# A change to a kernel

A Trainium2 kernel in raw Bass. Each change is traced through the code before it is run; then its result is given, and at the end why.

## The inputs

From the reference program:

~~~python
D_MODEL = 2048
BATCH = 1
SEQ = 256
DEPTH = 2
CHUNK = 64
Q_BLOCK = 128
N_A = DEPTH // 2
N_B = DEPTH - N_A
PLE_DIM = 256
RMS_EPS = 1e-6
NEG_INF = -1e30
SB_HEAD_DIM = 128
SB_HEADS = D_MODEL // SB_HEAD_DIM
SB_WIDTH = SB_HEADS * SB_HEAD_DIM
QK_NOPE_DIM = 128
QK_ROPE_DIM = 64
V_HEAD_DIM = 128
MLA_HEADS = D_MODEL // V_HEAD_DIM
Q_LORA_RANK = D_MODEL // 4
KV_LORA_RANK = D_MODEL // 4
MLA_WIDTH = MLA_HEADS * V_HEAD_DIM
QK_HEAD_DIM = QK_NOPE_DIM + QK_ROPE_DIM
ROPE_THETA = 10000.0
DEPTH_2 = 1
N_META = 16
MIX_WIDTH = D_MODEL
GLA_WIDTH = MIX_WIDTH // 2
POOL_WIDTH = MIX_WIDTH - GLA_WIDTH
GLA_HEADS = 4
GLA_DV = GLA_WIDTH // GLA_HEADS
GLA_DK = GLA_DV // 2
GLA_KW = GLA_HEADS * GLA_DK
GATE_RANK = 16
GATE_TAU = 16.0
POOL_WINDOWS = (2, 4, 8, 16)
POOL_GROUPS = len(POOL_WINDOWS)
POOL_GC = POOL_WIDTH // POOL_GROUPS
D_FF = 4 * D_MODEL
EPS = 1e-6
D_IN = 2 * GLA_KW + 2 * GLA_WIDTH + GATE_RANK + POOL_WIDTH
_drawn_inputs = setup_inputs
def setup_inputs(seed=0):
    out = dict(first_inputs(seed))
    for name, value in second_inputs(seed + 1).items():
        if name != "x":
            out[name + "_2"] = value
    return out
def setup_inputs(seed=0):
    import zlib
    import numpy as np
    out = dict(_drawn_inputs(seed))
    spreads = {}
    factors = {'norm1_w_2': 5.315,
     'gate_b_2': 6.104,
     'gla_norm_w_2': 8.0,
     'norm2_w_2': 14.298,
     'final_norm_w_2': 7.708,
     'pool_scale_2': 3.217}
    for name, (base, spread) in spreads.items():
        noise = np.random.default_rng([zlib.crc32(name.encode()), seed]).standard_normal(out[name].shape)
        drawn = base * np.exp(spread * noise) if base else spread * noise
        out[name] = __import__('jax').numpy.asarray(drawn.astype(out[name].dtype))
    for name, factor in factors.items():
        out[name] = (out[name] * factor).astype(out[name].dtype)
    return out
~~~

## The kernel

This version passes the check below. Parts that the changes do not touch are left out, as marked.

~~~python
from contextlib import ExitStack
import numpy as np
import concourse.bass as bass
from concourse import mybir
F32 = mybir.dt.float32
F32R = mybir.dt.float32r
ALU = mybir.AluOpType
ACT = mybir.ActivationFunctionType
AX = mybir.AxisListType.X
P = 128
SEQ = 256
TT = SEQ // P
D = 2048
KT = D // P
CH = 512
NCH = D // CH
QT = CH // P
EPS = 1e-6
NEG = -1e30
HEADS = 16
HD = 128
ROPE = 64
LORA = 512
LK = LORA // P
QHEAD = HD + ROPE
CHUNK = 64
META = 16
GLA_H = 4
DK = 128
DV = 256
GKW = GLA_H * DK
GRANK = 16
TAU = 16.0
WINDOWS = (2, 4, 8, 16)
PGC = 256
DFF = 4 * D
# ... lines 37 to 45 stand in the diff
LEN = SEQ + META
LPAD = 2 * META + SEQ
RING = 4
FIRST = {1: [2, 3], 2: [4], 3: [5], 4: [6], 5: [7]}
class Stage:
    def __init__(self, name, weight, chunks, units, kt, cols):
        self.name, self.weight, self.chunks, self.units, self.kt, self.cols = name, weight, chunks, units, kt, cols
        self.u0 = self.c0 = 0
def plan():
    deep = KT // 2
    st = [
        Stage("qk", "w_in_a", 8, deep, 2, CH), Stage("v", "w_in_a", 4, deep, 2, CH),
        Stage("g", "w_in_a", 4, deep, 2, CH), Stage("out_a", "w_out_a", 4, deep, 2, CH),
        Stage("ple0", "w_ple_proj", 4, 1, 2, CH), Stage("gate0", "w_ple_gate", 4, deep, 2, CH),
        Stage("ckv", "w_dkv", 2, deep, 2, KVC),
        Stage("cq", "w_in_b", 1, deep, 2, CH), Stage("uk", "w_uk", 8, 1, 4, 2 * HD), Stage("uv", "w_uv", 2, 2, 2, CH),
        Stage("uq", "w_uq", 1, 2, 2, 2 * QHEAD), Stage("uv2", "w_uv", 2, 2, 2, CH), Stage("attb", None, 11, 46, 2, CH),
        Stage("out_b", "w_out_b", 4, deep, 2, CH), Stage("ple1", "w_ple_proj", 4, 1, 2, CH),
        Stage("gate1", "w_ple_gate", 4, deep, 2, CH),
        Stage("q2", "w_in_2", 1, deep, 2, CH), Stage("k2", "w_in_2", 2, 4, 4, PGC), Stage("v2", "w_in_2", 4, 4, 4, PGC),
        Stage("pu", "w_in_2", 4, 4, 4, PGC), Stage("r2", "w_in_2", 2, deep, 2, CH),
        Stage("pool", "pool_w_2", 2, 1, 4, PGC), Stage("out2", "w_out_2", 4, deep, 2, CH),
# ... lines 68 to 72 left out
        s.u0, s.c0 = u, c
# ... lines 74 to 76 left out
def join(*hooks):
    return {u: [f for h in hooks for f in h.get(u, [])] for u in sorted({u for h in hooks for u in h})}
# ... lines 79 to 106 left out
def build(nc, w, const, out):
    S, units = plan()
    table, where = constants()
    ctx = ExitStack()
    with ctx:
# ... lines 112 to 119 left out
        KB = 1024
# ... lines 121 to 136 left out
        bhi = sb("bhi", [P, KT, SEQ], F32R, r1)
        blo = sb("blo", [P, KT, SEQ], F32R, r1 + 16 * KB)
# ... lines 139 to 146 left out
        gcol = sb("gcol", [P, P], F32, region(512))
# ... lines 148 to 157 left out
        mov = sb("mov", [P, TT, P // BLK, QT, BLK], F32, mov_at)
# ... lines 159 to 224 left out
        warm = sb("warm", [P, 2], F32, st_at + 896)
        acc = [[ctx.enter_context(nc.psum_tensor(f"acc{p}{t}", [P, CH], F32)) for t in range(TT)] for p in range(2)]
        tp = [ctx.enter_context(nc.psum_tensor(f"tp{p}", [P, CH], F32)) for p in range(2)]
        xb = [ctx.enter_context(nc.psum_tensor(f"xb{p}", [P, CH], F32)) for p in range(2)]
        def const_of(name, rows=P):
            a, n = where[name]
            return tab[0:rows, a:a + n]
        ident = const_of("ident")
        zeros = mov[:, 0, 0].rearrange("p f b -> p (f b)")
        GC = {"pre0": 0, "pre1": 16, "kv": 32, "norm1": 48, "norm2": 64, "kvl": 80, "ql": 84, "gla": 88, "pool": 90}
        RS = {"pre0": 0, "post": 1, "pre1": 2, "kvl": 3, "ql": 4, "norm1": 5, "norm2": 0, "final": 1, "norm2_sq": 3}
        sems = {}
        def sem(name):
            if name not in sems:
                sems[name] = ctx.enter_context(nc.semaphore(name))
            return sems[name]
        raw_full = [sem(f"raw_full{i}") for i in range(RING)]
        hi_done, lo_done = sem("hi_done"), sem("lo_done")
        unit_used = sem("unit_used")
        evac_act, evac_dve = sem("evac_act"), sem("evac_dve")
# ... lines 245 to 251 stand in the diff
        whole = ("gcol", "norms", "kr", "rsb", "qdec", "kend", "vT", "kvM")
        BATCH, n_all, n_split = {}, 0, 0
        for name, fs in order:
            for f in range(fs) if isinstance(fs, int) else fs:
                BATCH[name, f] = (n_all, n_split)
                n_all += 1
                n_split += 0 if name in whole else 1
        def shape_of(u):
            s = max((s for s in S.values() if s.u0 <= u), key=lambda s: s.u0)
            if s.name == "attb":
                c, k = (u - s.u0) // 6, (u - s.u0) % 6
                return s.kt, 2 * QHEAD if slot_units(c)[k][0] else CH
            return s.kt, s.cols
        def query_parts(slot):
            from_ = raw[:, slot, 0:4 * QHEAD].rearrange("p (k i c) -> p k i c", k=2, i=2)
            to = [a[:, slot, 0:4 * QHEAD].rearrange("p (k c) -> p k c", k=2) for a in (whi, wlo)]
            for part, at in ((slice(0, HD), slice(0, 2 * HD)), (slice(HD, QHEAD), slice(2 * HD, 2 * QHEAD))):
                yield (from_[:, :, :, part], *(a[:, :, at].rearrange("p k (i c) -> p k i c", i=2) for a in to))
        def norm_at(u):
            for name, key in (("ckv", "kv"), ("cq", "pre1")):
# ... lines 272 to 310 left out
        def _(sp):
# ... lines 312 to 355 left out
            for name in ("ple0", "gate0", "ckv", "cq", "uk", "uv", "uq", "uv2"):
# ... lines 357 to 384 left out
            sp.wait_ge(x_done, 16)
# ... lines 386 to 392 left out
            stage("out2")
# ... lines 394 to 403 left out
        def _(pe):
# ... lines 405 to 419 left out
            def operands(name, uu):
                if name == "mixed" and uu >= 4:
                    pe.wait_ge(sem("pool_split"), uu - 3)
                elif (name, uu // 2) in MOVED:
                    pe.wait_ge(sem("split_lo"), MOVED.index((name, uu // 2)) + 1)
# ... lines 425 to 453 left out
            def ready(name, f):
                j = f // 2
                if name == "x0":
                    pe.wait_ge(sem("x_first_in" if f == 0 else f"x_in{j}"), 16)
                elif name in X_DONE:
                    pe.wait_ge(x_done, X_DONE[name] + j + 1)
                elif name == "mixed":
                    evacuated(S["r2"].c0 + j)
                elif name == "x5":
                    pe.wait_ge(evac_dve, S["out2"].c0 + j + 1)
                else:
                    evacuated(S["g"].c0 + j if name == "ogA" else gate_chunk_at(j))
# ... lines 466 to 478 left out
            X_DONE = {"x1": 0, "x2": 4, "x3": 8, "x4": 12}
# ... lines 480 to 492 left out
            turn("x0", 0)
            fill(9)
            turn("x0", 1)
# ... lines 496 to 535 left out
            columns_of(0, need="x0", hooks=join(turns("x0", FIRST), {6 + l: [lambda l=l: turn_p(l)] for l in range(2)}))
# ... lines 537 to 550 left out
            def logits(c):
                if c == 0:
                    pe.wait_ge(sem("tab_in"), 16)
                    pe.wait_ge(tp_done, b[0])
                    pe.wait_ge(sem("qk_scaled"), 8)
# ... lines 556 to 595 left out
            def attention_of(n):
                return {uu: [lambda m=8 * n + uu: attention_part(m)] for uu in range(8)}
            for j in range(1, 4):
                product(S["v"], j, mhi, mlo, hooks=attention_of(j - 1))
            for j in range(4):
                hooks = attention_of(3 + j)
                if j == 3:
                    hooks = join(hooks, {6: [lambda: pe.wait_ge(sem("attA_o"), HEADS // 2)]}, turns("ogA", OG_EARLY))
# ... lines 604 to 607 left out
            def post(layer, y, x1, x2):
# ... lines 609 to 611 left out
                for j in range(4):
                    product(S[f"out_{ab}"], j, bhi, blo, need=y if j == 0 else None, free=gates_out if layer and j == 0 else None, hooks=turns(y, OG_LATE[y]) if j == 0 else {})
                for j in range(4):
                    product(S[f"ple{layer}"], j, phi[:, layer], plo[:, layer])
                    if j % 2:
                        for f in (j - 1, j):
                            turn(x1, f)
                for j in range(4):
                    hooks = {} if j else turns(x1, X1_LATE)
                    if layer and j == 3:
                        hooks = join(hooks, {6: [turn_meta]})
                    product(S[f"gate{layer}"], j, *((ahi, alo) if layer else (bhi, blo)), need=x1 if j == 0 else None, hooks=hooks)
            post(0, "ogA", "x1", "x2")
            product(S["ckv"], 0, ahi, alo, need="x2", hooks=turns("x2", LAST))
            product(S["ckv"], 1, ahi, alo)
            c = S["ckv"].c0
# ... lines 628 to 632 left out
            product(S["cq"], 0, ahi, alo, hooks=join({4: [kv_scaled]}, turns_staged("ckv", {5: [0, 1]}, c + 1, c), {7: [turn_k_rope]}))
            pe.wait_ge(tp_done, BATCH["ckv", 1][0] + 1)
# ... lines 635 to 702 left out
            for c in range(SLOTS):
                more = c + 1 < SLOTS
                for k, (query, uu) in enumerate(slot_units(c)):
# ... lines 706 to 711 left out
                    if not more and k == 2:
                        for f in range(2):
                            turn("ogB", f)
# ... lines 715 to 728 left out
            post(1, "ogB", "x3", "x4")
# ... lines 730 to 740 left out
            def latents():
                pe.wait_ge(tp_done, BATCH["x4", 7][0] + 1)
# ... lines 743 to 814 left out
            product(S["q2"], 0, x4hi, x4lo, need="x4", hooks=join(turns("x4", LAST), {7: [turn_rs]}))
# ... lines 816 to 861 left out
            product(S["r2"], 1, x4hi, x4lo, hooks=join({6: [heads_out]}, turns("mixed", MIXED_EARLY)))
# ... lines 863 to 885 left out
            for j in range(4):
                product(S["out2"], j, ahi, alo, need=None if j else "mixed", hooks={})
            def up(q, j):
# ... lines 889 to 892 left out
                elif j == 0:
                    evacuated(S["out2"].c0 + 2)
                elif j == 1:
                    pe.wait_ge(tp_done, b[0])
                    pe.wait_ge(sem("norm_ssum"), NORMS.index("norm2") + 1)
# ... lines 898 to 900 left out
                    else:
                        evacuated(S["out2"].c0 + 3)
                else:
                    pe.wait_ge(sem("up_z"), 4 * (n - 1))
                for uu in range(s.units):
                    if first_x:
                        for f in LAST.get(uu, []):
                            turn("x5", f)
                        operands("x5", uu)
# ... lines 910 to 958 left out
        def _(act):
            ptr = [0]
            def split_to(target, r=0):
                for u in range(ptr[0], target):
# ... lines 963 to 974 left out
                    else:
                        for k in range(kt):
                            c = slice(k * cols, (k + 1) * cols)
                            m = act.activation(whi[:, u % RING, c], raw[:, u % RING, c], ACT.Copy, scale=gcol[:, g + k:g + k + 1])
                        m.then_inc(hi_done, 1)
                ptr[0] = max(ptr[0], target)
            def along(s, j, hooks={}, r=0):
                for uu in range(s.units):
                    split_to(min(s.u0 + j * s.units + uu + 4, units), r)
                    for hook in hooks.get(uu, []):
                        hook()
            def his(name, dst, gain, plan):
                return {uu: [lambda f=f: hi_batch(name, f, dst, gain) for f in fs] for uu, fs in plan.items()}
            def hi_mixed(f):
# ... lines 989 to 991 left out
                for i in range(2):
                    g = GC["gla"] + i
                    m = act.activation(ahi[:, 2 * f + i, :], src[:, i, :], ACT.Copy, scale=gcol[:, g:g + 1])
# ... lines 995 to 999 left out
            def hi_batch(name, f, dst, gain=None, at=None):
# ... lines 1001 to 1005 left out
                else:
                    for i in range(2):
                        m = act.activation(dst[:, 2 * k + i, :], src[:, i, :], ACT.Copy, scale=gcol[:, gain + 2 * k + i:gain + 2 * k + i + 1])
                m.then_inc(tp_hi, 1)
            def bands_moved(name, c, q, par):
                if q == 0:
                    act.wait_ge(sem("flipped"), FLIPPED.index((name, c)) + 1)
                    if MOVED.index((name, c)):
                        act.wait_ge(sem("split_lo"), MOVED.index((name, c)))
                blocks = stg[:, par].rearrange("p t (f j b) -> p t f j b", f=QT, j=P // BLK)
                for i in range(P // BLK):
                    m = act.activation(mov[q * BLK:(q + 1) * BLK, :, i], blocks[i * BLK:(i + 1) * BLK, :, :, q, :], ACT.Copy)
                m.then_inc(sem("moved"), 1)
            def hi_moved(name, c, dst, gain=None):
                act.wait_ge(sem("moved"), P // BLK * (MOVED.index((name, c)) + 1))
                src = mov[:, :].rearrange("p t i f b -> p f (t i) b")
                to = dst[:, QT * c:QT * (c + 1), :].rearrange("p f (i b) -> p f i b", b=BLK)
                if gain is None:
                    m = act.activation(to, src, ACT.Copy)
                else:
                    for k in range(QT):
                        g = gain + QT * c + k
                        m = act.activation(to[:, k], src[:, k], ACT.Copy, scale=gcol[:, g:g + 1])
                m.then_inc(sem("split_hi"), 1)
# ... lines 1030 to 1038 left out
            def sqrt_of(norm, n=TT, width=D):
                act.wait_ge(sem("norm_ssum"), NORMS.index(norm) + 1)
# ... lines 1041 to 1047 left out
            for f in range(3):
                hi_batch("x0", f, mhi, GC["pre0"])
# ... lines 1050 to 1058 left out
            for uu in range(1, s.units):
                if uu < 6:
                    hi_batch("x0", uu + 2, mhi, GC["pre0"])
# ... lines 1062 to 1071 left out
            def qk_chunk(q, i=None):
                r = 0 if i is None else i * (2 * s.units)
                along(s, q, r=r)
# ... lines 1075 to 1109 left out
            def attention_of(n):
                def part(m):
                    c, r = m // 6, m % 6
                    if r == 1 and c < HEADS // 2:
                        if c:
                            act.wait_ge(sem("attA_lo"), c)
                        softplus_abs(c)
                    if r == 2 and 1 <= c <= HEADS // 2:
                        weights(c - 1)
                    if r == 2 and c < HEADS // 2:
                        softplus_exp(c)
                    if r == 3 and c < HEADS // 2:
                        softplus_log(c)
                    if r == 4 and c < HEADS // 2:
                        softplus_hi(c)
                return {uu: [lambda m=8 * n + uu: part(m)] for uu in range(8)}
# ... lines 1126 to 1130 left out
            for j in range(4):
                along(s, j, attention_of(j - 1) if j else {})
# ... lines 1133 to 1139 left out
            for j in range(4):
                along(s, j, join(attention_of(3 + j), his("ogA", bhi, None, OG_EARLY) if j == 3 else {}))
                ended(s, j)
                if j >= 2:
                    act.wait_ge(evac_dve, s.c0 + j - 1)
                silu_out(acc[(s.c0 + j) % 2], (s.c0 + j) % 2, "pre0")
            def meta_in():
                act.wait_ge(sem("meta_in"), 16)
                for i in range(4):
                    n = sq[0]
                    sq[0] += 1
                    act.wait_ge(sem("squares"), n - 1)
                    act.activation(xb[n % 2][0:META, 0:CH], metax[0:META, i * CH:(i + 1) * CH], ACT.Square,
                                   accum_out=ssqM[0:META, i:i + 1]).then_inc(sem("squares"), 1)
                act.wait_ge(sem("meta_scaled"), 1)
                act.activation(lhi[:, :, 0:META], scaledM[:, :, :], ACT.Copy).then_inc(tp_hi, 1)
                act.wait_ge(sem("latents_in"), 32)
                act.activation(gwT[:, :, 0:GRANK], graw[:, :, :], ACT.Copy).then_inc(sem("latents_hi"), 1)
            def meta_root():
                act.wait_ge(sem("metan_ssum"), 1)
                act.activation(rootM[0:META, :], ssumM[0:META, :], ACT.Sqrt, scale=1.0 / D, bias=eps[0:META, 0:1]).then_inc(sem("metan_root"), 1)
            def og_hi(y):
                hooks = {}
# ... lines 1163 to 1169 stand in the diff
                for j in range(4):
                    p = (s.c0 + j) % 2
                    along(s, j, join(his(y, bhi, None, OG_LATE[y]), og_hi(y)) if j == 0 else {})
                    ended(s, j)
                    act.wait_ge(sem("squares"), sq[0])
                    if j:
                        act.wait_ge(evac_act, s.c0 + j)
                    act.activation(xb[0][:, 0:CH], acc[p][0][:, :], ACT.Square, accum_out=ssq[:, 0, j:j + 1]).then_inc(sem("post_squared"), 1)
                    act.wait_ge(sem("post_gained"), 4 * layer + j + 1)
                    act.activation(xb[1][:, 0:CH], acc[p][1][:, :], ACT.Square, accum_out=ssq[:, 1, j:j + 1]).then_inc(evac_act, 1)
                    if j == 2:
                        act.activation(root[:, TT:TT + 1], eps_col, ACT.Sqrt).then_inc(sem("sqrt_ready"), 1)
                act.wait_ge(sem("sqrt_ready"), layer + 1)
                act.wait_ge(evac_act, s.c0 + 4)
                sqrt_of(f"post{layer}")
                s = S[f"ple{layer}"]
                for j in range(4):
                    p = (s.c0 + j) % 2
                    split_to(s.u0 + j + 4)
                    if j % 2:
                        for f in (j - 1, j):
                            hi_batch(x1, f, ahi if layer else bhi)
# ... lines 1192 to 1196 left out
                for j in range(4):
                    c, p = s.c0 + j, (s.c0 + j) % 2
                    def last_squares(j=j):
                        act.wait_ge(x_done, 8 * layer + 4 + j)
                        squares(norms, j - 1, x)
                    hooks = join({4: [last_squares]}, {6: [lambda j=j: hi_moved(x2, j - 1, x4hi if layer else ahi, gain)]}) if j else join(his(x1, ahi if layer else bhi, None, X1_LATE), {q: [lambda q=q: bands_moved(x1, 3, q, 1)] for q in range(2)},
                                                                    {3: [lambda: hi_moved(x1, 3, ahi if layer else bhi)]})
                    along(s, j, join(hooks, {6: [meta_in], 7: [meta_root]}) if layer and j == 3 else hooks)
# ... lines 1205 to 1208 left out
            def x_norm(layer, norms, junk=None):
                act.wait_ge(x_done, 8 * layer + 8)
                squares(norms, 3, x, junk)
                sqrt_of(norms)
            post(0, "ogA", "x1", "x2", None, "pre1")
# ... lines 1214 to 1218 left out
            s = S["ckv"]
            p = s.c0 % 2
            along(s, 0, join(his("x2", ahi, None, LAST), {5: [lambda: x_norm(0, "pre1")]}))
# ... lines 1222 to 1224 left out
            along(s, 1)
# ... lines 1226 to 1233 left out
            along(s, 0, his("ckv", kvhi, GC["kvl"], {5: [0, 1]}))
# ... lines 1235 to 1238 left out
            for j in range(s.chunks):
# ... lines 1240 to 1243 left out
                along(s, j)
# ... lines 1245 to 1247 left out
            def values_out(name, j, at, hooks={}):
                s = S[name]
                along(s, j, hooks)
# ... lines 1251 to 1276 left out
            along(S["uq"], 0)
# ... lines 1278 to 1282 left out
            for c in range(SLOTS):
                for query, uu in slot_units(c):
# ... lines 1285 to 1292 left out
                    if c == SLOTS - 1 and uu % 4 == 2:
                        for f in range(2):
                            hi_batch("ogB", f, bhi)
# ... lines 1296 to 1311 left out
            post(1, "ogB", "x3", "x4", GC["norm1"], "norm1")
# ... lines 1313 to 1316 left out
            along(s, 0, join(his("x4", x4hi, GC["norm1"], LAST), {5: [queries_norm]}))
# ... lines 1318 to 1349 left out
            def columns(name, j, dst, hooks={}):
                s = S[name]
                along(s, j, hooks)
# ... lines 1353 to 1380 left out
            for j in range(2):
                p = (s.c0 + j) % 2
                along(s, j, join({0: [lambda: hi_pooled(3)]}, his_mixed(MIXED_EARLY)) if j else
# ... lines 1384 to 1389 left out
            for j in range(2):
                c = s.c0 + j
                split_to(s.u0 + j + 1 + 3)
                for g in range(2):
# ... lines 1394 to 1397 left out
                    for i in range(2):
                        n = GC["pool"] + 4 * j + 2 * g + i
                        m = act.activation(zP[j][:, 2 * g + i, :], pool_bank(j, g)[i][:, SEQ:], ACT.Copy, scale=gcol[:, n:n + 1])
# ... lines 1401 to 1415 left out
            s = S["out2"]
            for j in range(4):
# ... lines 1418 to 1420 left out
                along(s, j, join({4: [last_squares]}, {6: [lambda j=j: hi_moved("x5", j - 1, x5hi, GC["norm2"])]}) if j else {2 * i + g: [lambda i=i, g=g: hi_pool(i, g)] for i in range(2) for g in range(2)})
                added(s, j)
            def x5_norm():
                act.wait_ge(evac_dve, S["out2"].c0 + 4)
                squares("norm2", 3, x, acc[(S["out2"].c0 + 3) % 2][0])
# ... lines 1426 to 1432 left out
            for q in range(DFF // D):
                s = S[f"up{q}"]
                for j in range(4):
                    if j:
                        hooks = up_his(4 * q + j - 1)
                    else:
                        hooks = {} if q else join(his("x5", x5hi, GC["norm2"], LAST), {4: [x5_norm]})
# ... lines 1440 to 1442 left out
                    along(s, j, hooks)
# ... lines 1444 to 1453 left out
                for j in range(4):
                    along(s, j, {} if j else up_his(4 * q + 3))
# ... lines 1456 to 1472 left out
        def _(dve):
            ptr = [0]
            def split_to(target, r=0):
                for u in range(ptr[0], target):
# ... lines 1477 to 1487 left out
                    else:
                        for k in range(kt):
                            c = slice(k * cols, (k + 1) * cols)
                            m = dve.scalar_tensor_tensor(out=wlo[:, u % RING, c], in0=raw[:, u % RING, c], scalar=gcol[:, g + k:g + k + 1],
# ... lines 1492 to 1494 left out
            def along(s, j, hooks={}, r=0, ahead={}):
                for uu in range(s.units):
                    for hook in ahead.get(uu, []):
                        hook()
                    split_to(min(s.u0 + j * s.units + uu + 4, units), r)
                    for hook in hooks.get(uu, []):
                        hook()
            def los(name, hi, lo, gain, plan):
                return {uu: [lambda f=f: lo_batch(name, f, hi, lo, gain) for f in fs] for uu, fs in plan.items()}
            def copies(name, dst, plan):
                return {uu: [lambda f=f: copy_batch(name, f, dst[:, 2 * f:2 * f + 2, :]) for f in fs] for uu, fs in plan.items()}
            def ended(s, j, r=0):
                dve.wait_ge(unit_used, s.u0 + (j + 1) * s.units + r)
            def bank(n):
                return tp[n % 2][:, :].rearrange("p (i t) -> p i t", i=2)
            def lo_batch(name, f, hi, lo, gain=None):
                n, k = BATCH[name, f]
                dve.wait_ge(tp_hi, k + 1)
                tiles = slice(2 * f, 2 * f + 2)
                if gain is None:
                    m = dve.tensor_tensor(lo[:, tiles, :], bank(n), hi[:, tiles, :].bitcast(F32), ALU.subtract)
                else:
                    for i in range(2):
                        g = gain(f, i) if callable(gain) else gain + 2 * f + i
                        m = dve.scalar_tensor_tensor(out=lo[:, 2 * f + i, :], in0=bank(n)[:, i, :], scalar=gcol[:, g:g + 1],
                                                     in1=hi[:, 2 * f + i, :].bitcast(F32), op0=ALU.mult, op1=ALU.subtract)
                m.then_inc(tp_done, 1)
            def flipped(src, c, par):
                for t in range(TT):
                    m = dve.transpose(stg[:, par, t, :], src[:, t, c * CH:(c + 1) * CH])
# ... lines 1525 to 1532 stand in the diff
                m.then_inc(sem("moved"), 1)
            def moves(name, c):
                return {1 + q: [lambda q=q: blocks_turned(name, c, q)] for q in range(P // BLK)}
            def lo_moved(name, c, hi, lo, gain=None):
                dve.wait_ge(sem("split_hi"), MOVED.index((name, c)) + 1)
                src = mov[:, :].rearrange("p t i f b -> p f (t i) b")
                from_hi, to = (a[:, QT * c:QT * (c + 1), :].rearrange("p f (i b) -> p f i b", b=BLK) for a in (hi, lo))
                if gain is None:
                    m = dve.tensor_tensor(to, src, from_hi.bitcast(F32), ALU.subtract)
                else:
                    for k in range(QT):
                        g = gain + QT * c + k
                        m = dve.scalar_tensor_tensor(out=to[:, k], in0=src[:, k], scalar=gcol[:, g:g + 1], in1=from_hi[:, k].bitcast(F32),
                                                     op0=ALU.mult, op1=ALU.subtract)
                m.then_inc(sem("split_lo"), 1)
            def copy_batch(name, f, dst, r=0):
                n = BATCH[name, f][0]
                dve.wait_ge(tp_full, n + 1 + r)
                dve.tensor_copy(dst, bank(n)).then_inc(tp_done, 1)
            def scaled(dst, src, norm, t):
# ... lines 1553 to 1556 left out
            def inverse_root(norm):
                dve.wait_ge(sem("norm_root"), NORMS.index(norm) + 1)
# ... lines 1559 to 1566 left out
            def norms_out(name, a, b_):
                n = BATCH[name, 0][0]
                dve.wait_ge(tp_full, n + 1)
                dve.tensor_copy(gcol[:, a:b_], tp[n % 2][:, a:b_]).then_inc(tp_done, 1)
            norms_out("gcol", 0, 16)
            dve.wait_ge(tp_done, 1)
            for f in range(3):
                lo_batch("x0", f, mhi, mlo, GC["pre0"])
# ... lines 1575 to 1582 left out
            for uu in range(1, s.units):
                if uu < 6:
                    lo_batch("x0", uu + 2, mhi, mlo, GC["pre0"])
                else:
                    n, k = BATCH["p", uu - 6]
                    dve.wait_ge(tp_hi, k + 1)
                    dve.tensor_tensor(plo[:, uu - 6], bank(n), phi[:, uu - 6].bitcast(F32), ALU.subtract).then_inc(tp_done, 1)
                split_to(s.u0 + uu + 3)
            norm_of("pre0")
            dve.wait_ge(sem("pre0_rs"), 1)
            s = S["qk"]
            tiles = [[acc[0][0], acc[0][1], acc[1][0], acc[1][1]], [xb[0], xb[1], tp[0], tp[1]]]
            dve.wait_ge(sem("ident_in"), 16)
            for t in range(TT):
                m = scaled(diagA[:, t, :], ident, "pre0", t)
            m.then_inc(sem("pre0_diag"), 1)
            def qk_scaled(q, i=None):
                dve.wait_ge(evac_dve, q + 1 if i is None else q + 1 + i * 2)
                at = QT * q if i is None else QT * q + i * 8
                dve.tensor_tensor(qkT[:, bass.ds(at, QT), :], qkT[:, bass.ds(at, QT), :], rsA[:, None, :].to_broadcast((P, QT, SEQ)),
                                  ALU.mult).then_inc(sem("qk_scaled"), 1)
            def rs_row_out():
                dve.wait_ge(sem("rsA_full"), 1)
                dve.tensor_copy(rsA[:, :], acc[0][0][:, 0:SEQ]).then_inc(sem("rsA_out"), 1)
                dve.wait_ge(sem("rsA_out"), 1)
# ... lines 1608 to 1614 stand in the diff
                    at = QT * q + ct if i is None else QT * q + ct + i * 8
                    row = qkT[:, bass.ds(at, 1), :]
                    m = dve.tensor_tensor(row, row, tiles[q % 2][ct][:, 0:SEQ].rearrange("p (o t) -> p o t", o=1), ALU.add)
                m.then_inc(evac_dve, 1)
            qk_chunk(0)
            qk_chunk(1)
            with dve.Fori(0, 3) as i:
                first = ptr[0]
                for q in (2, 3):
                    qk_chunk(q, i)
            ptr[0] = first + 3 * 2 * s.units
            def scores_out_a(c):
                dve.wait_ge(sem("attA_logits"), c + 1)
                dve.wait_ge(sem("tab_in"), 16)
                if c >= 2:
                    dve.wait_ge(sem("attA_out"), c - 1)
                for i in range(2):
                    dve.scalar_tensor_tensor(out=zA[:, c % 2, i, :], in0=xb[i][:, 0:3 * P], scalar=HD ** -0.5, in1=const_of("strict_neg"),
                                             op0=ALU.mult, op1=ALU.add).then_inc(sem("attA_z"), 1)
            def softplus(c):
                dve.wait_ge(sem("attA_t"), 3 * (c + 1))
# ... lines 1636 to 1650 left out
            def attention_of(n):
                def part(m):
                    c, r = m // 6, m % 6
                    if r == 0 and 2 <= c <= HEADS // 2:
                        outputs_out(c - 2)
                    if r == 0 and c < HEADS // 2:
                        scores_out_a(c)
                    if r == 2 and 1 <= c <= HEADS // 2:
                        less_sums(c - 1)
                    if r == 4 and c < HEADS // 2:
                        softplus_lo(c)
                    if r == 4 and c == HEADS // 2:
                        outputs_out(c - 1)
                return {uu: [lambda m=8 * n + uu: part(m)] for uu in range(8)}
            def softplus_of(n):
                return {uu: [lambda c=(8 * n + uu) // 6: softplus(c)] for uu in range(8) if (8 * n + uu) % 6 == 4 and (8 * n + uu) // 6 < HEADS // 2}
            s = S["v"]
            for j in range(4):
                along(s, j, ahead=softplus_of(j - 1) if j else {}, hooks=attention_of(j - 1) if j else {2: [lambda: qk_scaled(7)], 6: [lambda: norms_out("norms", 16, 98)]})
                ended(s, j)
                scaled(vA[:, 1, j * CH:(j + 1) * CH], acc[(s.c0 + j) % 2][1][:, :], "pre0", 1).then_inc(evac_dve, 1)
            def gated(c, p, j, outputs_done, n):
                dve.wait_ge(evac_act, c + 1)
                dve.wait_ge(outputs_done, n)
                cols = slice(j * CH, (j + 1) * CH)
# ... lines 1676 to 1682 stand in the diff
            rsM = rs[0:META, 7, 0:1]
            def meta_in():
                n, k = BATCH["meta", 0]
                dve.wait_ge(tp_full, n + 1)
                dve.tensor_tensor(scaledM[:, :, :], tp[n % 2][:, 0:KT * META].rearrange("p (k m) -> p k m", m=META),
                                  gcol[:, GC["norm1"]:GC["norm1"] + KT][:, :, None].to_broadcast((P, KT, META)), ALU.mult).then_inc(sem("meta_scaled"), 1)
                dve.wait_ge(tp_hi, k + 1)
                dve.tensor_tensor(llo[:, :, 0:META], scaledM[:, :, :], lhi[:, :, 0:META].bitcast(F32), ALU.subtract).then_inc(tp_done, 1)
                dve.wait_ge(sem("latents_hi"), 1)
                dve.tensor_tensor(gwT[:, :, GRANK:], graw[:, :, :], gwT[:, :, 0:GRANK].bitcast(F32), ALU.subtract).then_inc(sem("latents_lo"), 1)
                sq[0] += 4
                dve.wait_ge(sem("squares"), sq[0] + 6)
                dve.tensor_reduce(ssumM[0:META, :], ssqM[0:META, :], AX, ALU.add).then_inc(sem("metan_ssum"), 1)
            def meta_rs():
                dve.wait_ge(sem("metan_root"), 1)
                dve.reciprocal(rsM, rootM[0:META, :]).then_inc(sem("metan_rs"), 1)
            def og_lo(y):
                hooks = {}
# ... lines 1701 to 1707 stand in the diff
                for j in range(4):
                    p = (s.c0 + j) % 2
                    along(s, j, join(los(y, bhi, blo, None, OG_LATE[y]), og_lo(y)) if j == 0 else {})
                    ended(s, j)
                    if j == 0:
                        dve.wait_ge(sem(f"post_in{layer}"), 16)
                    cols = slice(j * CH, (j + 1) * CH)
                    dve.tensor_tensor(nat[:, 1, cols], acc[p][1][:, :], gains[:, cols], ALU.mult).then_inc(sem("post_gained"), 1)
                    dve.wait_ge(sem("post_squared"), 4 * layer + j + 1)
                    dve.tensor_tensor(nat[:, 0, cols], acc[p][0][:, :], gains[:, cols], ALU.mult).then_inc(evac_dve, 1)
                dve.wait_ge(evac_act, s.c0 + 4)
                dve.tensor_reduce(ssum[:, 0:TT], ssq[:, :, 0:4], AX, ALU.add).then_inc(sem("norm_ssum"), 1)
                inverse_root(f"post{layer}")
                dve.wait_ge(evac_dve, s.c0 + 4)
                dve.wait_ge(sem(f"post{layer}_rs"), 1)
                s = S[f"ple{layer}"]
                for j in range(4):
                    cols = slice(j * CH, (j + 1) * CH)
                    for t, done in enumerate((evac_dve, x_done)):
                        dve.scalar_tensor_tensor(out=x[:, t, cols], in0=nat[:, t, cols], scalar=rs[:, RS["post"], t:t + 1],
                                                 in1=x[:, t, cols], op0=ALU.mult, op1=ALU.add).then_inc(done, 1)
                    if j % 2:
                        for f in (j - 1, j):
                            lo_batch(x1, f, *((ahi, alo) if layer else (bhi, blo)))
                    split_to(s.u0 + j + 4)
                dve.wait_ge(x_done, 8 * layer + 4)
                flipped(x, 3, 1)
                s = S[f"gate{layer}"]
                for j in range(4):
                    c, p = s.c0 + j, (s.c0 + j) % 2
                    hooks = join(moves(x2, j - 1), {6: [lambda j=j: lo_moved(x2, j - 1, x4hi if layer else ahi, x4lo if layer else alo, gain)]}) if j else join(los(x1, ahi if layer else bhi, alo if layer else blo, None, X1_LATE),
                                                                    {q - 1: [lambda q=q: blocks_turned(x1, 3, q)] for q in (2, 3)},
                                                                    {3: [lambda: lo_moved(x1, 3, ahi if layer else bhi, alo if layer else blo)]})
                    along(s, j, join(hooks, {6: [meta_in], 7: [meta_rs]}) if layer and j == 3 else hooks)
# ... lines 1742 to 1745 left out
                    dve.tensor_tensor(x[:, :, cols], x[:, :, cols], pp[:, :, cols], ALU.add).then_inc(x_done, 1)
            post(0, "ogA", "x1", "x2", None, "pre1")
            s = S["ckv"]
            p = s.c0 % 2
            along(s, 0, join(los("x2", ahi, alo, None, LAST), {5: [lambda: norm_of("pre1")]}))
# ... lines 1751 to 1753 left out
            along(s, 1)
# ... lines 1755 to 1765 left out
            n = BATCH["kr", 0][0]
# ... lines 1767 to 1782 left out
            def roped_keys():
                dve.wait_ge(sem("tab_in"), 16)
                dve.wait_ge(evac_act, S["ckv"].c0 + 2)
                dve.wait_ge(evac_dve, S["ckv"].c0 + 2)
# ... lines 1787 to 1796 left out
            along(s, 0, join(los("ckv", kvhi, kvlo, GC["kvl"], {5: [0, 1]}), {2: [roped_keys], 7: [k_rope_out]}))
# ... lines 1798 to 1803 left out
            for j in range(s.chunks):
# ... lines 1805 to 1810 left out
                along(s, j)
# ... lines 1812 to 1814 left out
            def values_out(name, j, at, hooks={}):
                s = S[name]
                along(s, j, hooks)
# ... lines 1818 to 1859 left out
            along(S["uq"], 0)
# ... lines 1861 to 1866 left out
            for c in range(SLOTS):
                more = c + 1 < SLOTS
                scores_out(c)
                for k, (query, uu) in enumerate(slot_units(c)):
# ... lines 1871 to 1879 left out
                    if not more and k == 2:
                        for f in range(2):
                            lo_batch("ogB", f, bhi, blo)
# ... lines 1883 to 1887 left out
            post(1, "ogB", "x3", "x4", GC["norm1"], "norm1")
# ... lines 1889 to 1900 left out
            along(s, 0, join(los("x4", x4hi, x4lo, GC["norm1"], LAST), {5: [queries_norm], 7: [rs_out]}))
# ... lines 1902 to 1916 left out
            def columns(name, j, first, second, done, hooks={}):
                s = S[name]
                c = s.c0 + j
                along(s, j, hooks)
# ... lines 1921 to 2025 left out
            along(S["r2"], 0, {0: [lambda: pooled(0)], 2: [lambda: lo_pooled(0), lambda: pooled(1)],
                               4: [lambda: lo_pooled(1), lambda: pooled(2)], 6: [lambda: lo_pooled(2), lambda: pooled(3)]})
            along(S["r2"], 1, join({0: [lambda: lo_pooled(3)], 1: [lambda: heads_gated(0)]},
                                   los("mixed", ahi, alo, mixed_gain, MIXED_EARLY)))
            heads_gated(1)
            s = S["pool"]
            for j in range(2):
                c = s.c0 + j
                for g in range(2):
# ... lines 2035 to 2038 left out
                    for i in range(2):
                        n, z = GC["pool"] + 4 * j + 2 * g + i, zP[j][:, 2 * g + i, :]
                        m = dve.scalar_tensor_tensor(out=z, in0=pool_bank(j, g)[i][:, 0:SEQ], scalar=gcol[:, n:n + 1], in1=z,
# ... lines 2042 to 2052 left out
            def added(s, j):
# ... lines 2054 to 2056 left out
                x0, x1 = (x[:, t, j * CH:(j + 1) * CH] for t in range(TT))
                dve.tensor_tensor(x0, x0, stg[:, p, 0, :], ALU.add)
                dve.tensor_tensor(x1, x1, acc[p][1][:, :], ALU.add).then_inc(evac_dve, 1)
            for j in range(4):
                along(S["out2"], j, join(moves("x5", j - 1), {6: [lambda j=j: lo_moved("x5", j - 1, x5hi, x5lo, GC["norm2"])]}) if j else
                      {2 * i + g: [lambda i=i, g=g: lo_pool(i, g)] for i in range(2) for g in range(2)})
                added(S["out2"], j)
# ... lines 2064 to 2075 left out
            for q in range(DFF // D):
                s = S[f"up{q}"]
                for j in range(4):
# ... lines 2079 to 2081 left out
                    else:
                        hooks = {} if q else join(los("x5", x5hi, x5lo, GC["norm2"], LAST), {4: [norm2_squared]})
                    along(s, j, hooks)
# ... lines 2085 to 2092 left out
                for j in range(4 if q < DFF // D - 1 else 3):
                    along(s, j, {} if j else up_los(4 * q + 3))
# ... lines 2095 to 2106 left out
            along(s, 3)
# ... lines 2108 to 2129 left out
        def _(pool):
# ... lines 2131 to 2135 left out
            pool.wait_ge(x_done, 16)
# ... lines 2137 to 2163 left out
~~~

## The check

Each version is built for the chip and then run in the instruction-level simulator with its race detector on. The run must end, and the outputs must be finite and agree with the reference within bounds. A version can fail by a data race, a semaphore race, a deadlock, NaN or inf, wrong values, a read of memory that it has not written, or a refusal by the build. The simulator fills memory that was never written with NaN and refuses most reads of bytes that still belong to an earlier tile. The race detector takes semaphore waits and drains, with what follows from them, as order. Queue order serves between TensorE's matmuls and transposes, except in the row-tile case below; on another engine it does not order a compute instruction's write after an earlier compute instruction's read, whatever the distance. It also counts as data races, when nothing orders them, two engines on one PSUM bank and 32-partition quadrant, reads included; two matmuls from different row tiles of one tiling mode into one bank and quadrant; and two Pool instructions in which different Q7 cores both read or both write the same 16 partitions, the cores being counted from each operand's start partition. A wait on an engine's compute instruction covers its earlier compute instructions. Most reads of SBUF or PSUM bytes last written under another tensor's name are refused, padding included.

## Change 1, to the kernel above

~~~diff
--- before.py
+++ after.py
@@ -37,9 +37,9 @@
 LAST = {4: [6, 7]}
 BLK = 32
 FLIPPED = [("ogA", 3), ("x1", 3), ("ogB", 3), ("x3", 3)]
-MOVED = [(name, c) for name, cs in (("ogA", [3]), ("x1", [3]), ("x2", [0, 1, 2]), ("ogB", [3]), ("x3", [3]), ("x4", [0, 1, 2]), ("x5", [0, 1, 2])) for c in cs]
+MOVED = [(name, c) for name, cs in (("ogA", [2, 3]), ("x1", [3]), ("x2", [0, 1, 2]), ("ogB", [3]), ("x3", [3]), ("x4", [0, 1, 2]), ("x5", [0, 1, 2])) for c in cs]
 X1_LATE = {1: [4, 5]}
-OG_EARLY, OG_LATE = {6: [0, 1]}, {"ogA": {0: [2, 3], 2: [4, 5]}, "ogB": {0: [2, 3], 2: [4, 5]}}
+OG_EARLY, OG_LATE = {6: [0, 1]}, {"ogA": {0: [2, 3]}, "ogB": {0: [2, 3], 2: [4, 5]}}
 MIXED_EARLY = {7: [0, 1]}
 UNIT = 1024
 KVC = (LORA + ROPE) // 2
@@ -245,7 +245,7 @@
         tp_full, tp_hi, tp_done = sem("tp_full"), sem("tp_hi"), sem("tp_done")
         x_done = sem("x_done")
         NORMS = ("pre0", "post0", "pre1", "kvl", "ql", "post1", "norm1", "norm2")
-        order = [("gcol", 1), ("x0", 8), ("p", 2), ("norms", 1), ("ogA", [0, 1, 2, 3, 4, 5]), ("x1", 6), ("x2", [6, 7]), ("ckv", 2), ("kr", 1),
+        order = [("gcol", 1), ("x0", 8), ("p", 2), ("norms", 1), ("ogA", [0, 1, 2, 3]), ("x1", 6), ("x2", [6, 7]), ("ckv", 2), ("kr", 1),
                  ("cq", 2), ("ogB", [0, 1, 2, 3, 4, 5]), ("x3", 6), ("meta", 1),
                  ("x4", [6, 7]), ("rsb", 1), ("qdec", 2), ("kend", 2),
                  ("vT", 4), ("kvM", 1), ("mixed", 4), ("x5", [6, 7])]
@@ -1163,7 +1163,7 @@
                 if (y, 2) in MOVED:
                     hooks = join(hooks, {1: [lambda: hi_moved(y, 2, bhi)]})
                 if (y, 3) in FLIPPED:
-                    hooks = join(hooks, {1 + 2 * q: [lambda q=q: bands_moved(y, 3, q, 1)] for q in range(2)}, {4: [lambda: hi_moved(y, 3, bhi)]})
+                    hooks = join(hooks, {(2 + q if (y, 2) in MOVED else 1 + 2 * q): [lambda q=q: bands_moved(y, 3, q, 1)] for q in range(2)}, {4: [lambda: hi_moved(y, 3, bhi)]})
                 return hooks
             def post(layer, y, x1, x2, gain, norms):
                 s = S[f"out_{'ab'[layer]}"]
@@ -1525,8 +1525,10 @@
                 m.then_inc(sem("flipped"), 1)
             def blocks_turned(name, c, q):
                 src = nat if name.startswith("og") else x
+                if (name, c) in FLIPPED and MOVED.index((name, c)):
+                    dve.wait_ge(sem("split_lo"), MOVED.index((name, c)))
                 if q == 0:
-                    dve.wait_ge(x_done if name != "x5" else evac_dve, {"x2": 5, "x4": 13, "x5": S["out2"].c0 + 1}[name] + c)
+                    dve.wait_ge(x_done if name in ("x2", "x4") else evac_dve, {"ogA": S["g"].c0 + 1, "x2": 5, "x4": 13, "x5": S["out2"].c0 + 1}[name] + c)
                 for i in range(P // BLK):
                     m = dve.transpose(mov[q * BLK:(q + 1) * BLK, :, i],
                                       src[i * BLK:(i + 1) * BLK, :, c * CH:(c + 1) * CH].rearrange("p t (f j b) -> p t f j b", f=QT, j=P // BLK)[:, :, :, q, :])
@@ -1608,7 +1610,7 @@
                 qk_scaled(0)
             def qk_chunk(q, i=None):
                 r = 0 if i is None else i * (2 * s.units)
-                along(s, q, {7: [rs_row_out]} if q == 1 else {3: [lambda: qk_scaled(q - 1, i)]} if q else {}, r)
+                along(s, q, {6: [rs_row_out]} if q == 1 else {3: [lambda: qk_scaled(q - 1, i)]} if q else {}, r)
                 for ct in range(QT):
                     n = QT * q + ct + 1
                     dve.wait_ge(sem("qk_lo_out"), n if i is None else n + i * 8)
@@ -1676,7 +1678,8 @@
                 dve.tensor_tensor(nat[:, :, cols], nat[:, :, cols], stg[:, p, :, :], ALU.mult).then_inc(evac_dve, 1)
             s = S["g"]
             for j in range(4):
-                along(s, j, ahead=softplus_of(3 + j), hooks=join(attention_of(3 + j), los("ogA", bhi, blo, None, OG_EARLY) if j == 3 else {}))
+                along(s, j, ahead=softplus_of(3 + j), hooks=join(attention_of(3 + j), join(los("ogA", bhi, blo, None, OG_EARLY),
+                                                                             {2 * q + 1: [lambda q=q: blocks_turned("ogA", 2, q)] for q in range(P // BLK)}) if j == 3 else {}))
                 gated(s.c0 + j, (s.c0 + j) % 2, j, sem("attA_o"), 2 * (j + 1))
             dve.wait_ge(evac_dve, s.c0 + 4)
             flipped(nat, 3, 1)
@@ -1701,7 +1704,7 @@
                 if (y, 2) in MOVED:
                     hooks = join(hooks, {1: [lambda: lo_moved(y, 2, bhi, blo)]})
                 if (y, 3) in FLIPPED:
-                    hooks = join(hooks, {2 * q - 3: [lambda q=q: blocks_turned(y, 3, q)] for q in (2, 3)}, {4: [lambda: lo_moved(y, 3, bhi, blo)]})
+                    hooks = join(hooks, {(q if (y, 2) in MOVED else 2 * q - 3): [lambda q=q: blocks_turned(y, 3, q)] for q in (2, 3)}, {4: [lambda: lo_moved(y, 3, bhi, blo)]})
                 return hooks
             def post(layer, y, x1, x2, gain, norms):
                 s = S[f"out_{'ab'[layer]}"]
~~~

### Trace

1. The hunks in order.
- H1: `MOVED` gains `("ogA", 2)` at index 0, so later indices rise by 1; `OG_LATE["ogA"]` loses `2: [4, 5]`. Touches `moved`, `split_hi`, `split_lo`, `mov`, `bhi`/`blo` tiles 8 to 11.
- H2: `order` drops ogA batches 4 and 5; later `BATCH` numbers fall by 2 (`tp_full`, `tp_hi`, `tp_done`, `tp` parity).
- H3: ScalarE `og_hi("ogA")`: `bands_moved` q=0,1 move from uu 1,3 to uu 2,3; `hi_moved(ogA, 2)` appears at uu 1.
- H4: `blocks_turned` gains a `split_lo` wait for flipped chunks and an `evac_dve` wait for ogA at q=0.
- H5: `rs_row_out` moves from uu 7 to uu 6 of qk chunk 1 (`rsA_full`, `acc[0][0]`, `rsA`).
- H6: VectorE runs `blocks_turned("ogA", 2, q)` at uu 1, 3, 5, 7 of g chunk 3; it reads `nat` and writes `mov`.
- H7: VectorE `og_lo("ogA")`: `blocks_turned(ogA, 3, q)` moves from uu 1,3 to uu 2,3; `lo_moved(ogA, 2)` appears at uu 1.

2. Batch numbers (H1, H2). Before: gcol 0, x0 1 to 8, p 9 and 10, norms 11, ogA 12 to 17, x1 from 18. After: ogA 12 to 15, x1 from 16. The shift is 2, so `tp[n % 2]` keeps its parity. `turns`, `his` and `los` all read `OG_LATE[y]`, so the three engines drop the same two batches. The printed waits on `tp_done` use `BATCH[...]`, `b[0]` or the value 1. The body of `turn` is left out.

3. Counts on `moved`. Chunk (ogA,2), index 0: four VectorE increments; `hi_moved` waits for `P // BLK * 1` = 4. Chunk (ogA,3), index 1: two from ScalarE and two from VectorE; the wait is for 8. Can ogA 3 increments fill the count of 4? ScalarE issues them after `split_lo >= 1`, and VectorE now waits for `split_lo >= 1` too. That value follows `split_hi >= 1`, which follows `moved >= 4`. The threshold 4 is therefore met by the ogA 2 transposes only. (x1,3), index 2, waits for 12 behind `split_lo >= 2`; the last chunk, (x5,2), has index 13 and waits for 56.

4. The read of `nat` chunk 2 (H4, H6). The wait at q=0 is `evac_dve >= S["g"].c0 + 1 + 2`. `gated` for j raises `evac_dve` to c0 + j + 1, in line with `dve.wait_ge(evac_dve, s.c0 + 4)` after j=3. So c0 + 3 is `gated` j=2, the writer of columns 1024 to 1535. It was issued before `along(s, 3, ...)`, so the wait is met and orders the read. The later overwrite in `post` (j=2) sits behind the waits on `split_hi`, which follow `moved >= 4`. Operand shapes are those of the x2 calls, with `nat` in SBUF as the source.

5. First transposes into `mov`. Before the change the first VectorE transpose into `mov` came in out_a chunk 0. That first transpose now comes at uu 1 of g chunk 3, hook key `2 * 0 + 1`. `join` orders hooks by argument, so at uu 1 `part(49)` runs first, then the transposes into `mov[0:32, :, i]`. Two questions follow: who else uses `mov` under its own name, and who shares `mov_at`.
`zeros = mov[:, 0, 0]` is a view of `mov`; its readers (lines left out) are not printed. The allocation at `mov_at` and the tensors beside it are left out.

6. Attention against those writes. In g chunk 3, n = 6 and m = 48 to 55, with `HEADS // 2` = 8.
- m=48 (uu 0): c=8, r=0: VectorE `outputs_out(6)`.
- m=49 (uu 1): c=8, r=1: no VectorE attention work; transposes q=0.
- m=50 (uu 2): c=8, r=2: VectorE `less_sums(7)`, ScalarE `weights(7)`.
- m=51 (uu 3): transposes q=1.
- m=52 (uu 4): `outputs_out(7)`.
- m=53 (uu 5): transposes q=2; uu 6: `lo_batch` ogA 0 and 1; uu 7: transposes q=3.
The attention of the last head pair is thus still live while q=0 and q=1 write `mov`. If an attention buffer shared bytes with `mov`, the write would be unordered against ScalarE and TensorE. The printed lines show `zA` and `xb` for attention and no overlap with `mov`; the offsets that decide this are left out, so the question stays open and carries no finding.

7. Write after read on `mov` in out_a chunk 0. `hi_moved(ogA,2)` reads `mov` and raises `split_hi` to 1. `lo_moved(ogA,2)` waits for it, reads `mov`, raises `split_lo` to 1. ScalarE `bands_moved` q=0 has `MOVED.index` = 1, true, so it waits for `split_lo >= 1` before writing partitions 0 to 31; q=1 follows that wait. VectorE q=2 and q=3 write partitions 64 to 127 after their own earlier read; queue order does not serve for the detector, and the new `dve.wait_ge(sem("split_lo"), MOVED.index((name, c)))` closes it. For x2 chunk 1 the wait `x_done >= 6` covers the earlier `lo_moved`, as a wait on an engine's compute instruction covers its earlier compute instructions.

8. Writes to `bhi`/`blo` tiles 8 to 11. `hi_moved` writes `dst[:, 8:12, :]` at uu 1 of out_a chunk 0. The old `hi_batch` for f=4,5 wrote the same tiles at uu 2. ScalarE batches 0 and 1 already wrote `bhi` tiles 0 to 3 behind `attA_o >= 8` on TensorE. At uu 1 ScalarE has passed `hi_batch` ogA 2 and 3 at uu 0, whose transposes follow the whole of g chunk 3 on TensorE; attention is then finished. TensorE reads in `operands`: uu=4,5 give `uu // 2` = 2, in `MOVED`, wait `split_lo >= 1`; uu=6,7 wait `split_lo >= 2`. Unit uu uses tiles 2uu and 2uu+1, so uu 4,5 cover tiles 8 to 11, matching.

9. Deadlock in out_a chunk 0. ScalarE: uu 1 needs `moved >= 4`, raised in g chunk 3 with no dependence on ScalarE's later work. uu 2 needs `flipped >= 1` (issued before `post`) and `split_lo >= 1` (VectorE uu 1, which needs only `split_hi >= 1`). uu 4 needs `moved >= 8`: VectorE uu 2 and 3. `split_to` at step uu reaches unit uu+3, whose ring slot held unit uu-1. At uu 4 that needs TensorE unit 3, which depends on batches 2 and 3 alone. TensorE unit 4 needs only VectorE uu 1. No cycle forms.

10. H5. At uu 6 of chunk 1 VectorE has split through unit u0+8+9, instead of u0+8+10, before waiting for `rsA_full >= 1`. A hang needs TensorE to raise `rsA_full` only after the first unit not yet split, which is unit 2 of chunk 2. The copy reads `acc[0][0]`, the bank `tiles[0][0]` that chunk 2 writes, so chunk 2 has to follow `rsA_out`. The read stays behind `rsA_full`, and `qk_scaled(0)` needs `evac_dve >= 1`, raised in chunk 0. The TensorE side is left out.

11. Weighing. Counts on `moved`, `split_hi`, `split_lo` and the `tp` semaphores agree; no printed line gives a fault on any schedule. The riskiest new access is the VectorE write to `mov` during g chunk 3, beside live attention; its source is ordered by the `evac_dve` wait at q=0, and its reuse by the new `split_lo` wait. The sharing of `mov_at` is unprinted and could give a race or a refused read. On the printed lines the version is expected to pass.

Verdict before the run: it passes the check (chance of passing: 62 in 100).

### Result

The version passed the check. It also gave the right result on a Trainium2 chip.

## Why change 1 passed

A near version failed with a data race:

~~~text
RaceCondition: Single-core race (core 0)
WRITE(mov_76) without proper synchronization with prior op READ(mov_76) which is DVE instruction #288, but this WRITE is only synchronized with DVE instructions through #281.
Prior Instruction I-16866 : DVE TensorTensor wait:S[split_hi]>=1 out=[dt.float32r@blo_59_set+2048:[[4096, 128], [1, 1024]]] in=[dt.float32@mov_76_set:[[1024, 128], [32, 4], [128, 8], [1, 32]], dt.float32@bhi_58_set+2048:[[4096, 128], [1, 1024]]] op=AluOpType.subtract  update:S[split_lo]++1
Current Instruction I-16867 : DVE StreamTranspose out=[dt.float32@mov_76_set+65536:[[1024, 32], [512, 2], [1, 128]]] in=[dt.float32@nat_53_set+1600:[[4096, 32], [2048, 2], [128, 4], [1, 32]]] 
~~~

From that version to this one:

~~~diff
--- before.py
+++ after.py
@@ -1164,5 +1164,5 @@
                     hooks = join(hooks, {1: [lambda: hi_moved(y, 2, bhi)]})
                 if (y, 3) in FLIPPED:
-                    hooks = join(hooks, {1 + 2 * q: [lambda q=q: bands_moved(y, 3, q, 1)] for q in range(2)}, {4: [lambda: hi_moved(y, 3, bhi)]})
+                    hooks = join(hooks, {(2 + q if (y, 2) in MOVED else 1 + 2 * q): [lambda q=q: bands_moved(y, 3, q, 1)] for q in range(2)}, {4: [lambda: hi_moved(y, 3, bhi)]})
                 return hooks
             def post(layer, y, x1, x2, gain, norms):
@@ -1526,4 +1526,6 @@
             def blocks_turned(name, c, q):
                 src = nat if name.startswith("og") else x
+                if (name, c) in FLIPPED and MOVED.index((name, c)):
+                    dve.wait_ge(sem("split_lo"), MOVED.index((name, c)))
                 if q == 0:
                     dve.wait_ge(x_done if name in ("x2", "x4") else evac_dve, {"ogA": S["g"].c0 + 1, "x2": 5, "x4": 13, "x5": S["out2"].c0 + 1}[name] + c)
@@ -1703,5 +1705,5 @@
                     hooks = join(hooks, {1: [lambda: lo_moved(y, 2, bhi, blo)]})
                 if (y, 3) in FLIPPED:
-                    hooks = join(hooks, {2 * q - 3: [lambda q=q: blocks_turned(y, 3, q)] for q in (2, 3)}, {4: [lambda: lo_moved(y, 3, bhi, blo)]})
+                    hooks = join(hooks, {(q if (y, 2) in MOVED else 2 * q - 3): [lambda q=q: blocks_turned(y, 3, q)] for q in (2, 3)}, {4: [lambda: lo_moved(y, 3, bhi, blo)]})
                 return hooks
             def post(layer, y, x1, x2, gain, norms):
~~~

`MOVED` gains `("ogA", 2)`, so `mov` now holds two ogA chunks in turn inside out_a chunk 0. The weak place is the reuse of `mov` on VectorE: `lo_moved(ogA, 2)` reads all 128 partitions at uu 1, and `blocks_turned(ogA, 3, q)` then writes partitions 64 to 127. The deciding rule comes from the check: outside TensorE, queue order does not order a compute instruction's write after an earlier compute instruction's read.

The message names that pair. I-16866 is the `lo_moved` subtract (waits `split_hi>=1`, reads `mov_76`, writes `blo_59_set+2048`, tile 8 at 256 elements a tile). I-16867 is the first transpose of q=2: `+65536` is partition 64 at 1024 elements a partition, and `nat_53_set+1600` is column 3·512 + 2·32. In the near version the key `2 * q - 3` put q=2 at uu 1, directly behind the read, with no wait.

This version adds `dve.wait_ge(sem("split_lo"), MOVED.index((name, c)))`, value 1 for (ogA, 3). I-16866 itself raises `split_lo` to 1, so the transposes start after the read has completed. Moving the key to `q` adds distance and the `split_to` waits. In the kernel before the change (ogA, 3) had index 0, so no `lo_moved` read preceded these transposes.

The trace in hindsight. Step 7 decided it: it named the VectorE write after its own read of `mov` and the new `split_lo` wait, the pair in the near version's message. Step 11 ranked the write during g chunk 3 as the riskiest access, while the pair that raced in the near version was step 7's. The pass settles, for the checker, the doubts left open in steps 5, 6 and 11: `zeros` and the sharing of `mov_at` gave no race and no refused read. It also settles step 10's hang. Steps 2, 5, 6, 8 and 10 rested on left-out lines (`turn`, the readers of `zeros`, the allocation offsets, `hi_batch`'s waits, the producer of `rsA_full`).

To carry over. When a change adds one more use of a shared staging buffer, check each write into it against the previous use's last read, including a read on the same VectorE or ScalarE queue. The check accepts a wait on the semaphore that the read raises, not queue order or distance.
